# A change to a kernel

A Trainium2 kernel in raw Bass. Each change is traced through the code before it is run; then its result is given, and at the end why.

## The inputs

From the reference program:

~~~python
D_MODEL = 1024
BATCH = 1
SEQ = 256
DEPTH = 1
DA_HEADS = 8
DA_HEAD_DIM = 64
DA_V_DIM = 2 * DA_HEAD_DIM
DA_QK_W = DA_HEADS * 2 * DA_HEAD_DIM
DA_V_W = DA_HEADS * DA_V_DIM
Q_BLOCK = 128
DIL_PAIRS = ((128, 1), (512, 4), (2048, 16))
DIL_HEADS_PER_GROUP = 4
DIL_HEADS = DIL_HEADS_PER_GROUP * len(DIL_PAIRS)
DIL_HEAD_DIM = 64
DIL_W = DIL_HEADS * DIL_HEAD_DIM
DIL_OUT_W = DIL_HEADS_PER_GROUP * DIL_HEAD_DIM
N_BRANCH = 2
IN_COLS = 2 * DA_QK_W + DA_V_W + 3 * DIL_W + N_BRANCH * D_MODEL
ROPE_THETA = 500000.0
ROT_DIM = 16
D_FF = 2816
EPS = 1e-6
NEG = -1e30
N_META = 16
D_HY = 512
HY_GROUPS = 8
HY_SHORT = 3
HY_EMB = 33
HY_BANDS = (HY_EMB - 1) // 2
HY_FFN = 64
HY_TARGET = 1e-2
HY_DECAY_HI = 0.3
HY_DECAY_LO = 1.5
D_RG = 1024
RG_HEADS = 8
RG_HEAD_DIM = D_RG // RG_HEADS
RG_CONV = 4
RG_C = 8.0
PEER_HEADS = 8
N_KEYS = 128
N_EXPERTS = N_KEYS * N_KEYS
D_KEY = 256
D_HALF = D_KEY // 2
PEER_TOPK = 16
PEER_CHUNK = 16
D_IN = 3 * D_HY + 2 * D_RG + 2 * D_MODEL
def setup_inputs(seed=0):
    out = dict(first_inputs(seed))
    for name, value in second_inputs(seed + 1).items():
        if name != "x":
            out[name + "_2"] = value
    return out
def setup_inputs(seed=0):
    import zlib
    import numpy as np
    out = dict(_drawn_inputs(seed))
    spreads = {}
    factors = {'g_final_2': 8.287,
     'g_mix_2': 2.815,
     'b_gate_2': 7.675,
     'hy_conv_b_2': 2.895,
     'hy_b1_2': 2.889,
     'hy_freq_2': 8.0,
     'rg_gate_b_2': 27.47,
     'g_ffn_2': 30.728,
     'rg_conv_b_2': 6.03}
    for name, (base, spread) in spreads.items():
        noise = np.random.default_rng([zlib.crc32(name.encode()), seed]).standard_normal(out[name].shape)
        drawn = base * np.exp(spread * noise) if base else spread * noise
        out[name] = __import__('jax').numpy.asarray(drawn.astype(out[name].dtype))
    for name, factor in factors.items():
        out[name] = (out[name] * factor).astype(out[name].dtype)
    return out
~~~

## The kernel

This version passes the check below. Parts that the changes do not touch are left out, as marked.

~~~python
import math
from contextlib import ExitStack
import numpy as np
import concourse.bass as bass
from concourse import mybir
F32 = mybir.dt.float32
F32R = mybir.dt.float32r
I32 = mybir.dt.int32
U32 = mybir.dt.uint32
BF16 = mybir.dt.bfloat16
ALU = mybir.AluOpType
ACT = mybir.ActivationFunctionType
AX = mybir.AxisListType
P = 128
D = 1024
KT = D // P
T = 256
# ... lines 18 to 21 left out
EPS = 1e-6
DA_H = 8
# ... lines 24 to 61 left out
    by, hi, lo, before, slot = [], [], [], [], []
# ... lines 63 to 107 left out
LT = [(0, P), (P, P), (2 * P, NM)]
# ... lines 109 to 118 left out
def build(nc, x_d, meta_d, pos_d, stream_d, cols_d, w1_d, w2_d, w3_d, zt_d, decay_d, dft_d, idft_d, mask_d, sq_d, keys_d, out_d):
    with ExitStack() as ctx:
# ... lines 121 to 134 left out
        ident, swap, ones = square[:, 0, :], square[:, 1, :], square[:, 2, :]
# ... lines 136 to 138 left out
        sub_root_t, sub_rstd_t = stat[:, 0, 16:32], stat[:, 1, 16:32]
# ... lines 140 to 156 left out
        ps = ctx.enter_context(nc.psum_tensor("ps", [P, 8, 512], F32))
# ... lines 158 to 208 left out
        first = s.at
# ... lines 210 to 228 left out
        s = Space(arena, first + 4 * T)
        oa = s.take(DA_H, T)
        s.take(DA_H, T)
        merged = s.take(KT, T)
# ... lines 233 to 277 left out
        chunk_done = sem("chunk_done")
# ... lines 279 to 305 left out
        qk_ready = sem("qk_ready")
        va_copied, vd_copied, gate_copied = sem("va_copied"), sem("vd_copied"), sem("gate_copied")
        da_scores, da_nbias, da_exp, da_mixed = sem("da_scores"), sem("da_nbias"), sem("da_exp"), sem("da_mixed")
        da_turned, da_tcopied, da_out, ot_ready = sem("da_turned"), sem("da_tcopied"), sem("da_out"), sem("ot_ready")
        dl_scores, dl_nbias, dl_exp, dl_prob = sem("dl_scores"), sem("dl_nbias"), sem("dl_exp"), sem("dl_prob")
        dl_turned, dl_tcopied, dl_out, od_ready = sem("dl_turned"), sem("dl_tcopied"), sem("dl_out"), sem("od_ready")
        sub_sq, sub_sum, sub_var, sub_std, oa_ready = sem("sub_sq"), sem("sub_sum"), sem("sub_var"), sem("sub_std"), sem("oa_ready")
        sg_ready, merged_ready = sem("sg_ready"), sem("merged_ready")
        rg_tap, hy_tap, rg_sig, ix_ready = sem("rg_tap"), sem("hy_tap"), sem("rg_sig"), sem("ix_ready")
        rgg_copied, gg_gelu, gl_sig, rg_square = sem("rgg_copied"), sem("gg_gelu"), sem("gl_sig"), sem("rg_square")
        hy_conv, rg_conv, vx_ready = sem("hy_conv"), sem("rg_conv"), sem("vx_ready")
        vt_turned, vt_ready, spec_ready, ys_ready = sem("vt_turned"), sem("vt_ready"), sem("spec_ready"), sem("ys_ready")
        conv_out, hy_ready = sem("conv_out"), sem("hy_ready")
        rg_gated, rg_tanh, rg_den, rg_sqrt, rg_ready, decay_ready = (
            sem("rg_gated"), sem("rg_tanh"), sem("rg_den"), sem("rg_sqrt"), sem("rg_ready"), sem("decay_ready"))
        merged2_ready = sem("merged2_ready")
        lam_e, sp_ready, rg_rate = sem("lam_e"), sem("sp_ready"), sem("rg_rate")
        pq_copied, sc_out, sc_copied = sem("pq_copied"), sem("sc_out"), sem("sc_copied")
        cv_ready, ce_ready, ew_ready, ew_turned, ewt_ready = (
            sem("cv_ready"), sem("ce_ready"), sem("ew_ready"), sem("ew_turned"), sem("ewt_ready"))
        sel_ready, g_token, g_copied, g_gated, late_gated = sem("sel_ready"), sem("g_token"), sem("g_copied"), sem("g_gated"), sem("late_gated")
        gelu_ready, peer_act = sem("gelu_ready"), sem("peer_act")
        xt_turned, xt_ready, xt_added = sem("xt_turned"), sem("xt_ready"), sem("xt_added")
        half_out, part_out = sem("half_out"), sem("part_out")
        tok_summed, tok_std, tok_rstd = sem("tok_summed"), sem("tok_std"), sem("tok_rstd")
        tok_scaled, tok_scaled_act, tok_turned, out_act, out_dve = sem("tok_scaled"), sem("tok_scaled_act"), sem("tok_turned"), sem("out_act"), sem("out_dve")
        stored = sem("stored")
# ... lines 333 to 343 stand in the diff
        def ffn_up(base, j):
            return base + (1 if j == 0 else 3 * j)
        def ffn_down(base, j):
            return base + (3 * FT - 1 if j == FT - 1 else 3 * j + 4)
        def hi_part(c):
            if c >= START["experts"]:
                return peer_hi[:, SLOT[c], :]
            if SLOT[c] >= 2 * NW:
                return low_hi[:, SLOT[c] - 2 * NW, :]
            return main_hi[:, SLOT[c], :] if SLOT[c] < NW else more_hi[:, SLOT[c] - NW, :]
        def qk_bank(n):
            return ps[:, (4, 5, 2, 3, 0, 1)[n] if n < 6 else (4, 5, 3, 0)[(n - 6) % 4], :]
        def mix_bank(n):
            return ps[:, 4 + n % 4, 0:T]
        def in2_bank(n):
            return ps[:, (4, 5, 2, 3, 0, 1)[n % 6], :]
        def side_bank(n):
            return ps[:, (6, 7, 4, 5)[n % 4], :]
        def wq_bank(n):
            return ps[:, (1, 3)[n] if n < 2 else 4 + n % 2, :]
        def squares_at(n):
            return squared if n in (0, 2, 4) else sq
        def running(n, w):
            return squares_at(n)[:, 0, 0:w] if n in (2, 4, 6) else ps[:, 6, 512 - L:512 - L + w]
        def later(n, i, step):
            return i * step + n if step else n
        def expert_u(e):
# ... lines 371 to 433 left out
        def _(pool):
# ... lines 435 to 445 left out
            def ffn(base, first):
                for r in range(first, 4):
# ... lines 448 to 453 left out
            nc.gpsimd.memset(eps_half, 4.0 * EPS).then_inc(eps_set, 1)
            pool.wait_ge(eps_set, 1)
            nc.gpsimd.memset(eps_full, EPS).then_inc(eps_set, 1)
# ... lines 457 to 506 left out
        def _(act_e):
# ... lines 508 to 516 left out
            def root(n, w, half=False):
                act_e.wait_ge(ssq_ready, sums_before(n) + 1)
                for p, c in token_tiles(w):
                    ins = A(root_t[0:p, c], ps[0:p, 6, c], ACT.Sqrt, scale=(4.0 if half else 1.0) / D, bias=(eps_half if half else eps_full)[0:p, :])
                ins.then_inc(std_ready, 1)
            def sqrt_table():
                A(spare, eps_full, ACT.Sqrt)
# ... lines 524 to 526 left out
            def token_roots(f, base):
                def summed(n, src, into):
                    A(squares_tok[:, n, :], src, ACT.Square, accum_out=into).then_inc(tok_summed, 1)
                    if n:
                        act_e.wait_ge(tok_summed, 3 * f + n + 1)
                        act_e.wait_ge(part_ready, 2 * f + n)
                        A(root_t[:, n - 1:n], into, ACT.Sqrt, scale=4.0 / D, bias=sums_of[:, n - 1, 2:3]).then_inc(tok_std, 1)
# ... lines 534 to 557 left out
            sqrt_table()
# ... lines 559 to 626 left out
            sqrt_table()
# ... lines 628 to 660 left out
                    for q in range(2):
                        A(da_p[:, hd % 2, 2 * c + q, :], ps[:, 2 * (hd % 2) + c, q * T:(q + 1) * T], ACT.Exp,
                          bias=small[:, 48 + 8 * (hd % 2) + 2 * c + q:49 + 8 * (hd % 2) + 2 * c + q],
                          accum_out=small[:, 80 + 8 * (hd % 2) + 2 * c + q:81 + 8 * (hd % 2) + 2 * c + q]).then_inc(da_exp, 1)
            da_exps(0)
            for hd in range(DA_H):
                if hd + 1 < DA_H:
                    da_exps(hd + 1)
                hi_to(START["gates"] + hd + 3)
                act_e.wait_ge(da_turned, hd + 1)
                if hd >= 2:
                    act_e.wait_ge(da_out, hd - 1)
                A(da_at[:, hd % 2, :], ps[:, 6, :], ACT.Copy).then_inc(da_tcopied, 1)
            def dl_exps(j):
                act_e.wait_ge(dl_nbias, 2 * (j + 1))
                o = 98 + 10 * (j % 2)
                for q in range(2):
                    A(dl_p[j % 2][:, :, q, :], dl_p[j % 2][:, :, q, :], ACT.Exp, bias=small[:, o + q:o + 1 + q],
                      accum_out=small[:, o + 6 + q:o + 7 + q]).then_inc(dl_exp, 1)
            def dl_copy(j):
                act_e.wait_ge(dl_turned, j + 1)
                if j >= 2:
                    act_e.wait_ge(dl_out, j // 2)
                A(dl_pt[j % 2][:, :, :, :].rearrange("p a b c -> p a (b c)"), ps[:, 3 * (j % 2):3 * (j % 2) + 3, :], ACT.Copy).then_inc(dl_tcopied, 1)
            act_e.wait_ge(da_out, DA_H)
            A(ot[:, DA_H - 1, :], ps[:, 7, 0:T], ACT.Copy).then_inc(ot_ready, 1)
            for pair in range(DIL_H // 2):
# ... lines 688 to 693 stand in the diff
                if pair == 0:
                    act_e.wait_ge(dl_scores, 2)
                    for hd in range(DA_H):
                        act_e.wait_ge(ot_ready, hd + 1)
# ... lines 698 to 705 stand in the diff
            hi_to(START["proj_a"] + 2)
            act_e.wait_ge(gate_copied, 13)
            A(sg[:, 0:13, :], sg[:, 0:13, :], ACT.Sigmoid).then_inc(sg_ready, 1)
            act_e.wait_ge(gate_copied, 2 * KT)
            A(sg[:, 13:16, :], sg[:, 13:16, :], ACT.Sigmoid).then_inc(sg_ready, 1)
            for n in range(KT):
                hi_to(START["proj_a"] + n + 3)
                act_e.wait_ge(merged_ready, n + 1)
                A(merged_parts[:, 0, n, :], mix_bank(n), ACT.Copy).then_inc(merged_hi, 1)
            for n in range(KT):
                hi_to(START["out1"] + n + 4)
                if n == KT - 2:
                    sqrt_table()
                act_e.wait_ge(chunk_done, START["out1"] + n + 1)
                squared_in(3, n, out1_bank(n))
                if n == KT - 1:
                    root(3, T)
                A(h[:, n, 0:T], out1_bank(n), ACT.Copy, scale=col("g_post_mix", n)).then_inc(gy_ready, 1)
            for k in range(KT):
                act_e.wait_ge(x_ready, KT + k + 1)
                scaled_hi(4, k, "g_pre_ffn2")
            hi_to(START["ffn2"] + 4)
            root(4, T)
            ffn(1, START["ffn2"])
            sqrt_table()
            hi_to(START["rgx"] + 2)
# ... lines 732 to 787 left out
            for d in range(2):
                act_e.wait_ge(rg_den, d + 1)
                A(m_g[d][:, :, :], m_g[d][:, :, :], ACT.Sqrt).then_inc(rg_sqrt, 1)
# ... lines 791 to 809 left out
            for k in range(KT):
                hi_to(START["out2"] + k + 3)
                if k == KT - 1:
                    sqrt_table()
# ... lines 814 to 890 left out
            sqrt_table()
# ... lines 892 to 900 left out
            for n, (t, b) in enumerate(((0, 0), (0, 1), (1, 1))):
                act_e.wait_ge(xt_added, (1, 2, 4)[n])
                A(sq_out[:, n, :], x_tok[:, t, b * 512:(b + 1) * 512], ACT.Square, accum_out=sum_t[:, t, b:b + 1]).then_inc(tok_summed, 1)
                if n:
                    act_e.wait_ge(tok_summed, 6 + n + 1)
                    act_e.wait_ge(part_out, t + 1)
                    A(root_t[:, t:t + 1], sum_t[:, t, 1:2], ACT.Sqrt, scale=1.0 / D, bias=sum_t[:, t, 2:3]).then_inc(tok_std, 1)
# ... lines 908 to 911 left out
        def _(dve):
# ... lines 913 to 961 left out
            def residual_by_token(f, base, name):
# ... lines 963 to 966 left out
                V.tensor_scalar(sums_of[:, 0, 2:3], sums_of[:, 0, 0:1], 4.0 / D, 4.0 * EPS, ALU.mult, ALU.add).then_inc(part_ready, 1)
# ... lines 968 to 970 left out
                V.tensor_scalar(sums_of[:, 1, 2:3], sums_of[:, 1, 0:1], 4.0 / D, 4.0 * EPS, ALU.mult, ALU.add).then_inc(part_ready, 1)
# ... lines 972 to 1040 left out
            def ffn(f, base):
                def one(n, done, buf):
# ... lines 1043 to 1045 left out
                    V.tensor_tensor(both, both, rstd_out[:, 0:T].unsqueeze(1).to_broadcast([P, 2, T]), ALU.mult).then_inc(scaled, 1)
# ... lines 1047 to 1084 left out
            def between(n):
                if n in (7, 10, 13):
                    m = (n - 7) // 3
                    tn = LT[m][1]
# ... lines 1089 to 1148 left out
            def gate_scale(n):
                dve.wait_ge(chunk_done, START["gates"] + n + 1)
                V.tensor_tensor(sg[:, n, :], gate_bank(n), rstd_out[:, 0:T], ALU.mult).then_inc(gate_copied, 1)
# ... lines 1152 to 1168 left out
            for hd in range(DA_H):
# ... lines 1170 to 1174 left out
                gate_scale(hd)
# ... lines 1176 to 1178 left out
                dve.wait_ge(dl_scores, j // 2 + 1)
                if j >= 2:
                    dve.wait_ge(dl_turned, j - 1)
                p, o = dl_p[j % 2], 98 + 10 * (j % 2)
                for g in range(3):
                    link(V.tensor_tensor(p[:, g, :, :], ps[:, 3 * (j % 2) + g, :].rearrange("p (q k) -> p q k", q=2), mask[:, g, :, :], ALU.add))
                for q in range(2):
                    V.tensor_reduce(small[:, o + q:o + 1 + q], p[:, :, q, :], AX.XY, ALU.max, negate=True).then_inc(dl_nbias, 1)
            def dl_probs(j):
                dve.wait_ge(dl_exp, 2 * (j + 1))
                p, o = dl_p[j % 2], 98 + 10 * (j % 2)
                link(V.reciprocal(small[:, o + 8:o + 10], small[:, o + 6:o + 8]))
                for q in range(2):
                    V.tensor_scalar(p[:, :, q, :], p[:, :, q, :], small[:, o + 8 + q:o + 9 + q], None, ALU.mult).then_inc(dl_prob, 1)
            def dl_take(pair):
                dve.wait_ge(dl_out, pair + 1)
                V.tensor_copy(odt[:, pair, :], ps[:, 7, 0:T]).then_inc(od_ready, 1)
            dl_max(0)
            gate_scale(DA_H)
            dl_max(1)
            gate_scale(DA_H + 1)
            dl_probs(0)
            dl_probs(1)
            gate_scale(DA_H + 2)
            gate_scale(DA_H + 3)
            gate_scale(DA_H + 4)
            dl_max(2)
# ... lines 1206 to 1220 stand in the diff
                dve.wait_ge(oa_hi, hd + 1)
                low_part(oa_parts, oa, hd).then_inc(oa_lo, 1)
            gate_scale(15)
            dve.wait_ge(sg_ready, 2)
            dve.wait_ge(chunk_done, START["proj_a"])
            def merged_low(n):
                dve.wait_ge(merged_hi, n + 1)
                V.tensor_tensor(merged_parts[:, 1, n, :], mix_bank(n), merged_parts[:, 0, n, :].bitcast(F32), ALU.subtract).then_inc(merged_lo, 1)
            for n in range(KT):
                link(V.tensor_tensor(merged[:, n, :], acc(n), sg[:, 8 + n, :], ALU.mult))
            for n in range(KT):
                dve.wait_ge(chunk_done, START["proj_a"] + n + 1)
                link(V.tensor_tensor(mix_bank(n), mix_bank(n), sg[:, n, :], ALU.mult))
                V.tensor_tensor(mix_bank(n), merged[:, n, :], mix_bank(n), ALU.add).then_inc(merged_ready, 1)
                if n:
                    merged_low(n - 1)
            merged_low(KT - 1)
            add_squares(3)
            residual(3)
            add_squares(4, lambda k: scaled_lo(2, k - 3, "g_pre_ffn2") if k >= 3 else None)
            for k in range(KT - 3, KT):
                scaled_lo(2, k, "g_pre_ffn2")
            lo(START["ffn2"] + 4)
            keep_rstd(4)
            ffn(1, START["ffn2"])
            residual_by_token(1, START["ffn2"], "g_post_ffn2")
# ... lines 1247 to 1290 left out
            def rate(d):
# ... lines 1292 to 1294 left out
                V.tensor_tensor(r_g[d][:, :, :], r_g[d][:, :, :], small[:, 160 + 8 * d:168 + 8 * d].unsqueeze(2).to_broadcast([P, RT, tokens]), ALU.mult).then_inc(rg_rate, 1)
# ... lines 1296 to 1436 left out
            for t in range(2):
                link(V.tensor_copy(tif[:, t, :, :], tiu[:, t, :, :]))
                pair = tv[:, t, :, :].rearrange("p (h c) k -> p h c k", c=2)
                for i0, i1, js, at in ROWS:
                    ins = V.tensor_tensor(cand[:, t, :, at:at + (i1 - i0) * js].rearrange("p h (i j) -> p h i j", j=js),
                                          pair[:, :, 0, i0:i1].unsqueeze(3).to_broadcast([P, PH, i1 - i0, js]),
                                          pair[:, :, 1, 0:js].unsqueeze(2).to_broadcast([P, PH, i1 - i0, js]), ALU.add)
# ... lines 1444 to 1446 left out
                V.tensor_tensor(ew[:, 2, t, :].rearrange("p (h k) -> p h k", k=TOPK), cv[:, t, :, :],
                                cv[:, t, :, 0:1].to_broadcast([P, PH, TOPK]), ALU.subtract).then_inc(cv_ready, 1)
# ... lines 1449 to 1451 left out
            link(V.tensor_copy(every.rearrange("p i k h -> p i (k h)"), io16.unsqueeze(2).to_broadcast([P, TOPK, PH * TOPK])))
# ... lines 1453 to 1466 left out
            for t in range(2):
                keyf = tif[:, t, :, :].rearrange("p (h c) k -> p c k h", c=2)
                link(V.tensor_copy(key_b[:, t, :].rearrange("p (c k h) -> p c k h", c=2, k=TOPK), keyf))
                for c in range(2):
                    spot = spot_b[:, c, t, :].rearrange("p (k h) -> p k h", h=PH)
                    key = key_b[:, t, :].rearrange("p (c k h) -> p c k h", c=2, k=TOPK)[:, c, :, :]
                    link(V.tensor_tensor(hot, spot.unsqueeze(1).to_broadcast([P, TOPK, TOPK, PH]), every, ALU.is_equal))
                    link(V.tensor_tensor(hot, hot, key.unsqueeze(2).to_broadcast([P, TOPK, TOPK, PH]), ALU.mult))
# ... lines 1475 to 1481 left out
            V.tensor_tensor(wts, wts, small[:, 208:224].unsqueeze(2).to_broadcast([P, 2 * PH, TOPK]), ALU.mult).then_inc(ew_ready, 1)
# ... lines 1483 to 1492 left out
            def of_pair(tokens, n, wide):
                return tokens[:, 8 * n:8 * n + 8].unsqueeze(2).to_broadcast([P, 8, wide])
            def tables(n):
                V.tensor_tensor(place_hot[n % 2], iota[:, 0:16].unsqueeze(1).to_broadcast([P, 8, 16]), of_pair(first_place, n, 16), ALU.is_equal)
                link(V.tensor_tensor(row_hot, iota[:, 0:8].unsqueeze(1).to_broadcast([P, 8, 8]), of_pair(first_row, n, 8), ALU.is_equal))
                link(V.tensor_tensor(row_weight[n % 2], row_hot, of_pair(weight, n, 8), ALU.mult))
            def select(q):
# ... lines 1500 to 1503 left out
                V.tensor_tensor(second, iota.unsqueeze(1).to_broadcast([P, 4, NK]), second_key[:, 4 * q:4 * q + 4].unsqueeze(2).to_broadcast([P, 4, NK]), ALU.is_equal)
                hot = place_hot[q // 2 % 2][:, t, :].unsqueeze(2).to_broadcast([P, 4, 8, 16])
                row = row_weight[q // 2 % 2][:, t, :].unsqueeze(3).to_broadcast([P, 4, 8, 16])
# ... lines 1507 to 1591 left out
            def part_of(t, b):
                V.tensor_scalar(sum_t[:, t, 2:3], sum_t[:, t, b:b + 1], 1.0 / D, EPS, ALU.mult, ALU.add).then_inc(part_out, 1)
# ... lines 1594 to 1626 left out
        def _(pe):
            M = nc.tensor.matmul
            def land(c):
                pe.wait_ge(landed[c % NS], 16 * (c // NS + 1))
            def tile_whole(c, out, rhs, nk, slot_cols):
                land(c)
                for k in range(nk):
                    ins = M(out, ring[:, c % NS, slot_cols + k * P:slot_cols + (k + 1) * P], rhs(k), start=(k == 0), stop=(k == nk - 1))
                return ins
            def low(c, i=0, step=0):
                pe.wait_ge(lo_pool if BY[c] == "pool" else lo_dve, later(LO[c], i, step))
            def product(out, c, cols_at, parts, start, stop):
                w_hi, w_lo = hi_part(c)[:, cols_at:cols_at + P], ring_lo[:, c % NS, cols_at:cols_at + P]
                M(out, w_hi, parts[0], start=start, stop=False, skip_group_check=True)
                M(out, w_hi, parts[1], start=False, stop=False, skip_group_check=True)
                return M(out, w_lo, parts[0], start=False, stop=stop, skip_group_check=True)
            def tile(c, out, parts, ready=None, beside=None):
                low(c)
                for k in range(KT):
                    if ready:
                        pe.wait_ge(ready[0], ready[1] + k + 1)
                    ins = product(out, c, k * P, parts(k), k == 0, k == KT - 1)
                    if beside:
                        if k == KT - 1:
                            ins.then_inc(chunk_done, 1)
                        beside(k)
                return ins
            def h_real(k):
                return h_parts[0][:, k, NM:L], h_parts[1][:, k, NM:L]
# ... lines 1656 to 1662 stand in the diff
                pe.wait_ge(sq_added, added_before(n) + KT - 1 - (n in LAST_APART))
                for t, (t0, tn) in enumerate(LT[0:2] if w == T else LT):
                    ins = M(ps[0:tn, 6, t:t + 1], squares_at(n)[:, 0, t0:t0 + tn], ones[:, 0:1], start=(t == 0), stop=n not in LAST_APART, skip_group_check=True)
                if n in LAST_APART:
                    pe.wait_ge(sq_ready, KT * (sums_before(n) + 1))
                    for t, (t0, tn) in enumerate(LT[0:2]):
                        ins = M(ps[0:tn, 6, t:t + 1], squares_at(n)[:, KT - 1, t0:t0 + tn], ones[:, 0:1], start=False, stop=True, skip_group_check=True)
                ins.then_inc(ssq_ready, 1)
            def spread_rstd(n, w=T):
                pe.wait_ge(rstd_ready, sums_before(n) + 1)
                for t, (t0, tn) in enumerate(LT[0:2] if w == T else LT):
                    ins = spread(ps[:, 7, t0:t0 + tn], rstd_t[0:tn, t:t + 1], tn)
                ins.then_inc(rstd_spread, 1)
            def warm_up(n, bank=6):
                for _ in range(n):
                    M(ps[:, bank, T:T + P], ident, ident, start=True, stop=True)
            def opening(first, outs, begins, parts, hi_sem, lo_sem, seen, n=None, late=(0, 0, 0, 0), w=T, sum_at=None, spread_at=None, spread_low=KT - 1):
                for step in range(KT + max(late)):
                    if step < KT:
                        pe.wait_ge(hi_sem, seen + step + 1)
                    for m, out in enumerate(outs):
                        c, k = first + m, step - late[m]
                        if not 0 <= k < KT:
                            continue
                        if k == 0:
                            low(c)
                        M(out, hi_part(c)[:, k * P:(k + 1) * P], parts(k)[0], start=(k == 0 and begins[m]), stop=False, skip_group_check=True)
                        M(out, ring_lo[:, c % NS, k * P:(k + 1) * P], parts(k)[0], start=False, stop=False, skip_group_check=True)
# ... lines 1691 to 1696 left out
                for pair in range(0, len(outs), 2):
                    for k in range(KT):
                        pe.wait_ge(lo_sem, seen + k + 1)
                        for m in (pair, pair + 1):
                            ins = M(outs[m], hi_part(first + m)[:, k * P:(k + 1) * P], parts(k)[1], start=False, stop=(k == KT - 1), skip_group_check=True)
                            if k == KT - 1:
                                ins.then_inc(chunk_done, 1)
                        if n is not None and pair == 0 and spread_at is None and k == spread_low:
                            spread_rstd(n, w)
            pe.wait_ge(warm_set, 1)
            for _ in range(13):
                M(ps[:, 7, 0:T], warm[:, 0:P], warm, start=True, stop=True)
            def ffn(f, base):
# ... lines 1710 to 1725 left out
                def first(j, buf, i=0, step=0):
                    half(j, buf, 0, i, step)
                    half(j, buf, 1, i, step)
                def second(j, buf, begin, end, i=0, step=0):
                    c = ffn_down(base, j)
                    low(c, i, step)
                    for t in range(2):
                        a_hi, a_lo = (part[:, buf, t * P:(t + 1) * P] for part in ffn_act)
                        for b in range(2):
                            w_hi, w_lo = (part[:, b * 512:(b + 1) * 512] for part in (hi_part(c), ring_lo[:, c % NS, :]))
                            M(by_token(t, b), a_hi, w_hi, start=begin, stop=False)
                            M(by_token(t, b), a_hi, w_lo, start=False, stop=False)
                            ins = M(by_token(t, b), a_lo, w_hi, start=False, stop=end)
# ... lines 1739 to 1741 left out
                def turn(m, i=0, step=0):
                    pe.wait_ge(act_ready, i * 2 + (f * FT + m - 1) if step else f * FT + m - 1)
                    first(m, m % 2, i, 2 * step)
# ... lines 1745 to 1756 left out
                if f == 0:
# ... lines 1758 to 1761 left out
                    M(ps[0:FW, 7, 0:L], w1[0:2 * HB + 1, :], zt[0:2 * HB + 1, :], start=True, stop=True).then_inc(flt_pe, 1)
# ... lines 1763 to 1765 left out
                    M(ps[0:FW, 7, 0:L], w2[0:FW, :], hdn[0:FW, :], start=True, stop=True).then_inc(flt_pe, 1)
# ... lines 1767 to 1774 left out
            def turn_back(f):
                for n, (t, b) in enumerate(((0, 0), (1, 0), (0, 1), (1, 1))):
                    pe.wait_ge(*((y_scaled, 3 * f + n + 1) if n < 3 else (y_scaled_act, f + 1)))
                    for k in range(4 * b, 4 * b + 4):
                        ins = nc.tensor.transpose(turned_x(k)[:, t * P:(t + 1) * P], y_tok[:, t, k * P:(k + 1) * P], ident)
# ... lines 1780 to 1783 left out
            def between(n):
# ... lines 1785 to 1787 left out
                if n in (8, 11, 14):
                    m = (n - 8) // 3
                    t0, tn = LT[m]
# ... lines 1791 to 1794 left out
                    for d in range(2):
                        where = slice(0, P) if m < 2 else end_rows(d)
                        positions = slice(m, T, 2) if m < 2 else slice(T, L)
                        ins = M(ps[where, 1 + d, :], hdn[0:FW + 1, positions], w3[0:FW + 1, d * HY:(d + 1) * HY], start=True, stop=True)
                    ins.then_inc(flt_pe, 1)
                if n in (17, 20):
# ... lines 1801 to 1803 left out
                    for odd in range(2):
                        M(ps[:, 1 + odd, :], dft[:, odd, d, 0:P], src[:, odd, :], start=True, stop=False)
                    for odd in range(2):
                        rows = end_rows(2 * odd + d)
                        ins = M(ps[:, 1 + odd, :], dft_end[rows, 0:P], src[rows, 2, :], start=False, stop=True)
                    ins.then_inc(flt_pe, 1)
                if n == 23:
                    pe.wait_ge(flt_k, 10)
                    for m in range(3):
                        for d, src in ((0, ksum), (1, kdif)):
                            rows = slice(0, P) if m < 2 else end_rows(d)
                            table = dft[:, m, d, P:FW_T] if m < 2 else dft_end[rows, P:FW_T]
                            ins = M(ps[end_rows(d), 1 + d, :], table, src[rows, m, :], start=(m == 0), stop=(m == 2))
# ... lines 1817 to 1819 left out
            M(ps[:, 1, 0:2], ones, small[:, 0:2], start=True, stop=True).then_inc(lam_sum, 1)
# ... lines 1821 to 1826 left out
                tile(START["qk"] + n, qk_bank(n)[:, 0:T], h_real).then_inc(chunk_done, 1)
                for m in range(turned, min(turned + 2, n)):
                    between(m + 1)
                    turned = m + 1
            pe.wait_ge(flt_k, 12)
            pe.wait_ge(qk_ready, 26)
            for name, width, b0 in (("va", D, 0), ("vd", 3 * DIL_H * DH, 4)):
                if b0:
                    pe.wait_ge(qk_ready, 28)
                for k in range(KT):
                    c = START[name] + k
                    low(c)
                    for t in range(2):
                        tokens = slice(NM + t * P, NM + (t + 1) * P)
                        for n in range(2):
                            w = min(512, width - 512 * n)
                            for m, (a, b) in enumerate(((0, hi_part(c)), (0, ring_lo[:, c % NS, :]), (1, hi_part(c)))):
                                ins = M(ps[:, b0 + 2 * t + n, 0:w], h_parts[a][:, k, tokens], b[:, n * 512:n * 512 + w], start=(k == 0 and m == 0), stop=(k == KT - 1 and m == 2))
                    ins.then_inc(chunk_done, 1)
            pe.wait_ge(va_copied, 4)
            def da_score(hd):
                if hd >= 2:
                    pe.wait_ge(da_exp, 4 * (hd - 1))
                for c in range(2):
                    r0 = DH * c
                    for q in range(2):
                        ins = M(ps[:, 2 * (hd % 2) + c, q * T:(q + 1) * T], qk[r0:r0 + DH, hd, q * P:(q + 1) * P], qk[r0:r0 + DH, 8 + hd, :], start=True, stop=True)
# ... lines 1854 to 1860 stand in the diff
            def da_values(hd):
                pe.wait_ge(da_tcopied, hd + 1)
                if hd:
                    pe.wait_ge(ot_ready, hd)
                for kt in range(2):
                    ins = M(ps[:, 7, 0:T], va[:, kt, hd * P:(hd + 1) * P], da_at[:, hd % 2, kt * T:(kt + 1) * T], start=(kt == 0), stop=(kt == 1))
                ins.then_inc(da_out, 1)
            da_score(0)
            for hd in range(DA_H):
                if hd + 1 < DA_H:
                    da_score(hd + 1)
                if hd == 0:
                    pe.wait_ge(vd_copied, 4)
                gate_tile(hd)
                if hd:
                    da_values(hd - 1)
                pe.wait_ge(da_mixed, 2 * (hd + 1))
                for kt in range(2):
                    for q in range(2):
                        ins = nc.tensor.transpose(ps[:, 6, kt * T + q * P:kt * T + (q + 1) * P], da_a[:, hd % 2, q, kt * P:(kt + 1) * P], ident)
                ins.then_inc(da_turned, 1)
            def dl_score(pair):
                if pair:
                    pe.wait_ge(dl_tcopied, 2 * pair)
                else:
                    pe.wait_ge(gate_copied, DA_H)
                for g in range(3):
                    for q in range(2):
                        for r in range(2):
                            r0, n = DH * r, (DIL_H * g + 2 * pair) // 2
                            ins = M(ps[:, 3 * r + g, q * T:(q + 1) * T], qk[r0:r0 + DH, 16 + n, q * P:(q + 1) * P], qk[r0:r0 + DH, 22 + n, :], start=True, stop=True)
                ins.then_inc(dl_scores, 1)
            def head_sums(hd):
                pe.wait_ge(sub_sq, hd + 1)
                if hd == 0:
# ... lines 1896 to 1904 stand in the diff
                    for kt in range(2):
                        for q in range(2):
                            ins = nc.tensor.transpose(ps[:, 3 * (j % 2) + g, kt * T + q * P:kt * T + (q + 1) * P], dl_p[j % 2][:, g, q, kt * P:(kt + 1) * P], ident)
                ins.then_inc(dl_turned, 1)
# ... lines 1909 to 1915 stand in the diff
                    for r in range(2):
                        r0, g, kt = DH * r, n // 2, n % 2
                        at = (DIL_H * g + 2 * pair + r) * DH
                        ins = M(ps[r0:r0 + DH, 7, 0:T], vd[:, kt, at:at + DH], dl_pt[r][:, g, kt, :], start=(n == 0), stop=(n == 5), skip_group_check=True)
                ins.then_inc(dl_out, 1)
            dl_score(0)
            da_values(DA_H - 1)
            gate_tile(DA_H)
            pe.wait_ge(ot_ready, DA_H)
            gate_tile(DA_H + 1)
            gate_tile(DA_H + 2)
            gate_tile(DA_H + 3)
            dl_turn(0)
            dl_turn(1)
# ... lines 1930 to 1949 stand in the diff
                ins = tile_whole(c, acc(n), lambda k: odt[:, k, :], 2, (n % 4) * 2 * P)
                if n % 4 == 3:
                    ins.then_inc(chunk_done, 1)
            for n in range(KT):
                if n >= 4:
                    pe.wait_ge(merged_lo, n - 3)
                elif n == 2:
                    pe.wait_ge(gate_copied, 16)
                tile(START["proj_a"] + n, mix_bank(n), lambda k: (oa_parts[:, 0, k, :], oa_parts[:, 1, k, :]), (oa_lo, 0) if n == 0 else None).then_inc(chunk_done, 1)
            def merged_of(k):
                return merged_parts[:, 0, k, :], merged_parts[:, 1, k, :]
            pe.wait_ge(merged_ready, 1)
            opening(START["out1"], [out1_bank(0), out1_bank(1)], (True, True), merged_of, merged_hi, merged_lo, 0)
            for n in range(2, KT):
                if n >= 4:
                    pe.wait_ge(gy_ready, n - 3)
                tile(START["out1"] + n, out1_bank(n), merged_of).then_inc(chunk_done, 1)
            warm_up(4, 5)
            sum_of(3)
            warm_up(2, 5)
            spread_rstd(3)
            warm_up(6)
            ffn(1, START["ffn2"])
            turn_back(1)
            opening(START["rgx"], [in2_bank(m)[:, 0:L] for m in range(4)], (True,) * 4, lambda k: (early_rgx[0][:, k, :], early_rgx[1][:, k, :]),
                    early_hi, early_lo, 0, 6, (0, 0, KT, KT), L, KT + 1, KT + 6)
            for n in range(4, RT):
# ... lines 1977 to 1985 left out
            for d in range(2):
                w = L if d == 0 else T
                for g in range(2):
                    c = START["rggate"] + 2 * d + g
                    land(c)
                    for t in range(RT):
# ... lines 1992 to 1998 left out
                        M(side_bank(n)[:, 0:w], ring[:, c % NS, t * P:(t + 1) * P], xc[d][:, t, :], start=True, stop=True).then_inc(rg_gated if t < RT - 1 else chunk_done, 1)
                    if d == 0 and g == 0:
                        pe.wait_ge(vx_ready, HYT)
                        for n, (t0, tn) in enumerate(LT):
                            positions = slice(n, T, 2) if n < 2 else slice(T, L)
                            for c in range(HYT):
                                ins = nc.tensor.transpose(ps[0:tn, n, c * P:(c + 1) * P], hu[:, c, positions], ident)
                            ins.then_inc(vt_turned, 1)
            def spectrum(n):
                if n == 0:
                    pe.wait_ge(vt_ready, 6)
                    for odd in range(2):
                        for d in range(2):
                            M(ps[:, 2 * odd + d, :], dft[:, odd, d, 0:P], vt(odd), start=True, stop=False)
                    for odd in range(2):
                        for d in range(2):
                            rows = end_rows(2 * odd + d)
                            ins = M(ps[:, 2 * odd + d, :], dft_end[rows, 0:P], vt(2)[rows, :], start=False, stop=True)
                else:
                    pe.wait_ge(ys_ready, 2)
                    for m in range(3):
                        for d in range(2):
                            rows = slice(0, P) if m < 2 else end_rows(d)
                            table = dft[:, m, d, P:FW_T] if m < 2 else dft_end[rows, P:FW_T]
                            ins = M(ps[end_rows(d), d, :], table, vt(m)[rows, :], start=(m == 0), stop=(m == 2))
                ins.then_inc(spec_ready, 1)
            def conv_back(c):
# ... lines 2026 to 2030 left out
                M(out.rearrange("p (a t) -> p a t", a=2), ys[0:3 * NM, 2, 0, at], idft_end[0:3 * NM, :].rearrange("p (t a) -> p a t", a=2), start=True, stop=False)
                for odd in range(2):
                    for d in range(2):
                        ins = M(out[:, odd * P:(odd + 1) * P], ys[:, odd, d, at], idft[:, d, odd:T:2], start=False, stop=(odd == 1 and d == 1))
# ... lines 2035 to 2070 left out
            warm_up(6, 5)
            sum_of(7)
            warm_up(2, 5)
            pe.wait_ge(x_ready, 32)
            spread_rstd(7)
            warm_up(4, 5)
            def key_scores(n):
# ... lines 2078 to 2083 left out
                for t in range(2):
                    ins = M(ps[:, 2 * t + g % 2, (n % 4) * P:(n % 4 + 1) * P], pq[:, n, t * P:(t + 1) * P], keys[:, n, :], start=True, stop=True)
# ... lines 2086 to 2097 left out
            def first(e, i=0, step=0):
# ... lines 2099 to 2103 left out
            def bank_product(e, c, t, b, begin, end):
                a_hi, a_lo = (part[:, e % 3, t * P:(t + 1) * P] for part in peer_part)
                w_hi, w_lo = (part[:, b * 512:(b + 1) * 512] for part in (hi_part(c), ring_lo[:, c % NS, :]))
                M(by_token(t, b), a_hi, w_hi, start=begin, stop=False)
                M(by_token(t, b), a_hi, w_lo, start=False, stop=False)
                return M(by_token(t, b), a_lo, w_hi, start=False, stop=end)
# ... lines 2110 to 2117 left out
            def turn_tokens(t):
                if t:
                    pe.wait_ge(xt_ready, 2)
                for k in range(KT):
                    ins = nc.tensor.transpose(ps[:, 6 + k // 4, k % 4 * P:(k % 4 + 1) * P], x[:, k, NM + t * P:NM + (t + 1) * P], ident)
                ins.then_inc(xt_turned, 1)
            first(0)
            first(1)
            with pe.Fori(0, N_EARLY // 6 - 1) as i:
                for m in range(2, 8):
                    pe.wait_ge(gelu_ready, i * 6 + (m - 1))
                    first(m, i, 6)
            for e in range(N_EARLY - 4, N_EARLY):
                pe.wait_ge(gelu_ready, e - 1)
                first(e)
            pe.wait_ge(ew_ready, 1)
            for n in range(3):
                for t in range(2):
                    ins = nc.tensor.transpose(ps[:, 1 + n, t * P:(t + 1) * P], ew[:, n, t, :], ident)
                ins.then_inc(ew_turned, 1)
            def four(q):
# ... lines 2139 to 2141 left out
                for m in range(4):
                    ins = M(quad_bank(q)[:, m * P:(m + 1) * P], sels[q % 2][0][:, m, :], sels[q % 2][1][:, m, :], start=True, stop=True)
                ins.then_inc(g_token, 1)
            for q in range(QUADS + 1):
                for e in range(up_to(q - 1), up_to(q)):
                    pe.wait_ge(gelu_ready, e - 1)
                    first(e)
# ... lines 2149 to 2157 left out
                    second(m, i=i, step=6, los=3)
            turn_tokens(0)
            first(NA)
            first(NA + 1)
            second(NA)
            turn_tokens(1)
            with pe.Fori(0, N_PAIRS - 1) as i:
                for m in range(2, 8):
                    pe.wait_ge(gelu_ready, i * 6 + (NA + m - 1))
                    first(NA + m, i, 6)
                    second(NA + m - 1, i=i, step=6)
            for e in range(NK - 6, NK - 1):
                pe.wait_ge(gelu_ready, e - 1)
                first(e)
                second(e - 1)
            pe.wait_ge(gelu_ready, NK - 2)
            first(NK - 1)
            def piece_of(e, t, b):
                return bank_product(e, base + expert_v(e), t, b, False, e == NK - 1)
            low(base + expert_v(NK - 2))
            pe.wait_ge(peer_act, NK - 1)
            for t, b in ((0, 0), (0, 1), (1, 0)):
                piece_of(NK - 2, t, b)
            low(base + expert_v(NK - 1))
            pe.wait_ge(peer_act, NK)
            piece_of(NK - 1, 0, 0).then_inc(y_done, 1)
            piece_of(NK - 1, 0, 1).then_inc(y_done, 1)
# ... lines 2185 to 2192 stand in the diff
                        ins = nc.tensor.transpose(turned_back(t, b, j), x_tok[:, t, k * P:(k + 1) * P], ident)
                    ins.then_inc(tok_turned, 1)
def _by_tile(w, t=P):
    k, n = w.shape
    return w.reshape(k // P, P, n // t, t).transpose(2, 1, 0, 3).reshape(n // t, P, -1)
def _by_row(w):
    return w.reshape(w.shape[0] // P, P, w.shape[1])
def _stream(i):
    def lagged(first, second):
        out = [first[0]]
        for j in range(1, len(second)):
            out += [first[j], second[j - 1][None]]
        return out + [second[-1][None]]
    def mlp(gu, down):
        up = _by_tile(gu)
        return lagged([np.stack([up[j], up[FT + j]]) for j in range(FT)], _by_row(down))
    w = i["w_in"][0]
    cuts = np.cumsum([0, D, D, D, 768, 768, 768, D, D])
    qa, ka, va, qd, kd, vd, ga, gb = (w[:, a:b] for a, b in zip(cuts[:-1], cuts[1:]))
    w2 = i["w_in_2"][0]
    cuts = np.cumsum([0, HY, HY, HY, D, D, 2 * D])
    x0, x1, v, rx, rg, gl = (w2[:, a:b] for a, b in zip(cuts[:-1], cuts[1:]))
    pad = np.zeros((D, D - 768), np.float32)
    u = i["peer_u_2"][0].reshape(NK, NK, KT, P).transpose(0, 3, 2, 1).reshape(NK, P, D)
    vv = i["peer_v_2"][0].reshape(NK, NK, D)
    parts = (
        mlp(i["w_gu1"][0], i["w_down1"][0])
# ... lines 2220 to 2254 left out
def _constants():
# ... lines 2256 to 2278 left out
    sq = np.stack([np.eye(P, dtype=f32), swap, np.ones((P, P), f32)], 1)
# ... lines 2280 to 2304 left out
~~~

## The check

Each version is built for the chip and then run in the instruction-level simulator with its race detector on. The run must end, and the outputs must be finite and agree with the reference within bounds. A version can fail by a data race, a semaphore race, a deadlock, NaN or inf, wrong values, a read of memory that it has not written, or a refusal by the build. The simulator fills memory that was never written with NaN and refuses most reads of bytes that still belong to an earlier tile. The race detector takes semaphore waits and drains, with what follows from them, as order. Queue order serves between TensorE's matmuls and transposes, except in the row-tile case below; on another engine it does not order a compute instruction's write after an earlier compute instruction's read, whatever the distance. It also counts as data races, when nothing orders them, two engines on one PSUM bank and 32-partition quadrant, reads included; two matmuls from different row tiles of one tiling mode into one bank and quadrant; and two Pool instructions in which different Q7 cores both read or both write the same 16 partitions, the cores being counted from each operand's start partition. A wait on an engine's compute instruction covers its earlier compute instructions. Most reads of SBUF or PSUM bytes last written under another tensor's name are refused, padding included.

## Change 1, to the kernel above

~~~diff
--- before.py
+++ after.py
@@ -333,11 +333,15 @@
         N_SMALL, N_CONST = 5, 18
         def acc(n):
             return ps[:, n // 2, (n % 2) * T:(n % 2 + 1) * T]
+        def head_sum(c):
+            return ps[:, 7, c:c + 1] if c < DA_H else ps[:, 6, T + c:T + c + 1]
         def token_tiles(w):
             return ((P, slice(0, 2)), (NM, slice(2, 3)))[:1 if w == T else 2]
         def rstd(w):
             return ps[:, 7, 0:w]
         def gate_bank(n):
+            if n == 14:
+                return ps[:, 7, T:2 * T]
             return ps[:, 4 + n % 2 if n < DA_H else 7 if n in (9, 11) else 6, 0:T]
         def real(buf, k):
             return buf[:, k, NM:L]
@@ -688,6 +692,10 @@
                 for j in (2 * pair, 2 * pair + 1):
                     dl_exps(j)
                     hi_to(START["gates"] + DA_H + 3 + j + pair)
+                if pair:
+                    sqrt_table()
+                    act_e.wait_ge(sub_var, 2)
+                    A(sub_root_t, sub_root_t, ACT.Sqrt).then_inc(sub_std, 1)
                 for j in (2 * pair, 2 * pair + 1):
                     hi_to(min(START["gates"] + DA_H + 5 + j + pair, START["proj_b"] - 1))
                     dl_copy(j)
@@ -698,8 +706,6 @@
                         A(merged[:, hd, :], ot[:, hd, :], ACT.Square).then_inc(sub_sq, 1)
                     act_e.wait_ge(dl_out, 1)
                     A(odt[:, 0, :], ps[:, 7, 0:T], ACT.Copy).then_inc(od_ready, 1)
-            act_e.wait_ge(sub_var, 1)
-            A(sub_root_t, sub_root_t, ACT.Sqrt).then_inc(sub_std, 1)
             for hd in range(DA_H):
                 act_e.wait_ge(oa_ready, hd + 1)
                 A(oa_parts[:, 0, hd, :], oa[:, hd, :], ACT.Copy).then_inc(oa_hi, 1)
@@ -1206,15 +1212,17 @@
             dl_max(3)
             dl_probs(2)
             dl_probs(3)
-            gate_scale(DA_H + 5)
             dve.wait_ge(sub_sum, 1)
             f = (1.0 - LAMBDA_INIT) ** -2
-            V.tensor_scalar(sub_root_t, ps[:, 7, 0:2 * DA_H], f / P, f * EPS, ALU.mult, ALU.add).then_inc(sub_var, 1)
+            V.tensor_scalar(sub_root_t[:, 0:DA_H], ps[:, 7, 0:DA_H], f / P, f * EPS, ALU.mult, ALU.add).then_inc(sub_var, 1)
+            V.tensor_scalar(sub_root_t[:, DA_H:2 * DA_H], ps[:, 6, T + DA_H:T + 2 * DA_H], f / P, f * EPS, ALU.mult, ALU.add).then_inc(sub_var, 1)
+            gate_scale(DA_H + 5)
             dve.wait_ge(sub_std, 1)
             V.reciprocal(sub_rstd_t, sub_root_t).then_inc(sub_rstd, 1)
             gate_scale(14)
-            dl_take(1)
             for hd in range(DA_H):
+                if hd == DA_H - 1:
+                    dl_take(1)
                 dve.wait_ge(sub_spread, hd // 2 + 1)
                 V.scalar_tensor_tensor(oa[:, hd, :], ot[:, hd, :], col("g_subln"), acc(hd), ALU.mult, ALU.mult).then_inc(oa_ready, 1)
             for hd in range(DA_H):
@@ -1656,7 +1664,7 @@
             def h_all(k):
                 return h_parts[0][:, k, :], h_parts[1][:, k, :]
             def spread(out, column, tn):
-                return M(out, column.to_broadcast([tn, P]), ident[0:tn, 0:tn], start=True, stop=True)
+                return nc.tensor.transpose(out, column.to_broadcast([tn, P]), ident[0:tn, 0:tn])
             def sum_of(n, w=T):
                 if n:
                     pe.wait_ge(std_ready, sums_before(n))
@@ -1854,7 +1862,7 @@
                 ins.then_inc(da_scores, 1)
             def gate_tile(n, beside=None):
                 if n >= 2:
-                    pe.wait_ge(gate_copied, n - 1 if n < DA_H or DA_H < n < 13 else n)
+                    pe.wait_ge(gate_copied, n - 1 if n < DA_H or DA_H < n < 13 or n > 13 else n)
                 ins = tile(START["gates"] + n, gate_bank(n), h_real, None, beside)
                 if not beside:
                     ins.then_inc(chunk_done, 1)
@@ -1896,9 +1904,11 @@
                     pe.wait_ge(od_ready, 1)
                 for t in range(2):
                     c = 2 * hd + t
-                    ins = M(ps[:, 7, c:c + 1], merged[:, hd, t * P:(t + 1) * P], ones[:, 0:1], start=True, stop=True)
+                    ins = M(head_sum(c), merged[:, hd, t * P:(t + 1) * P], ones[:, 0:1], start=True, stop=True)
                 if hd == DA_H - 1:
                     ins.then_inc(sub_sum, 1)
+            def sums_beside(first):
+                return lambda k: head_sums(first + k // 2) if k % 2 else None
             def dl_turn(j):
                 pe.wait_ge(dl_prob, 2 * (j + 1))
                 for g in range(3):
@@ -1909,7 +1919,7 @@
             def dl_values(pair):
                 pe.wait_ge(dl_tcopied, 2 * (pair + 1))
                 if pair:
-                    pe.wait_ge(sub_var, 1)
+                    pe.wait_ge(gate_copied, 15)
                 else:
                     pe.wait_ge(gate_copied, DA_H + 4)
                 for n in range(6):
@@ -1930,20 +1940,21 @@
             gate_tile(DA_H + 4)
             dl_score(1)
             dl_values(0)
-            gate_tile(DA_H + 5, head_sums)
+            gate_tile(DA_H + 5, sums_beside(0))
+            gate_tile(14, sums_beside(4))
             dl_turn(2)
             dl_turn(3)
-            gate_tile(14)
-            dl_values(1)
+            gate_tile(15)
             pe.wait_ge(sub_rstd, 1)
+            pe.wait_ge(dl_tcopied, 4)
             for hd in range(DA_H):
                 for t in range(2):
                     c = 2 * hd + t
                     ins = spread(acc(hd)[:, t * P:(t + 1) * P], sub_rstd_t[:, c:c + 1], P)
                 if hd % 2:
                     ins.then_inc(sub_spread, 1)
+            dl_values(1)
             pe.wait_ge(od_ready, DIL_H // 2)
-            gate_tile(15)
             pe.wait_ge(oa_ready, DA_H)
             for n in range(KT):
                 c = START["proj_b"] + n // 4
@@ -2185,8 +2196,11 @@
             piece_of(NK - 2, 1, 1).then_inc(chunk_done, 1)
             piece_of(NK - 1, 1, 0).then_inc(y_done, 1)
             piece_of(NK - 1, 1, 1).then_inc(chunk_done, 1)
+            warm_up(8, 7)
             for t in range(2):
                 for b in range(2):
+                    if t and not b:
+                        warm_up(5, 7)
                     pe.wait_ge(*((tok_scaled_act, t + 1) if b == t else (tok_scaled, t + 1)))
                     for j in range(4):
                         k = 4 * b + j
~~~

### Trace

1. Hunks in order.
- H1: `head_sum(c)`: bank 7 column c for c<8, bank 6 column 256+c otherwise (264..271). `gate_bank(14)` becomes `ps[:, 7, 256:512]`.
- H2, H3: the ACT Sqrt of `sub_root_t` moves before the pair-1 `dl_copy`, waits `sub_var` 2, with `sqrt_table()` in front.
- H4: DVE variance becomes two reads (bank 7, bank 6); `gate_scale(13)` moves after them; `dl_take(1)` moves to hd 7.
- H5: `spread` becomes a transpose.
- H6: `gate_tile` waits `gate_copied` n-1 for n>13.
- H7: `head_sums` writes `head_sum(c)`; new `sums_beside`.
- H8: `dl_values(1)` waits `gate_copied` 15 instead of `sub_var` 1.
- H9: PE order is now gate 13, gate 14, `dl_turn(2)`, `dl_turn(3)`, gate 15, spreads, `dl_values(1)`; new wait `dl_tcopied` 4.
- H10: `warm_up(8, 7)` and `warm_up(5, 7)` at the end, writing `ps[:, 7, 256:384]`.

2. Banks of the gate tiles: 8→6, 9→7, 10→6, 11→7, 12→6, 13→6, 14→7 (upper half), 15→6. Waits on `gate_copied`: n=12 waits 11, n=13 waits 13, n=14 waits 13, n=15 waits 14. DVE scales the gates in order, so `gate_copied` = n+1 after `gate_scale(n)`.

3. Gate 13, bank 6 columns 0:256. It waits 13, which means `gate_scale(12)` has read bank 6. Beside it, k=1,3,5,7 run `head_sums(0..3)`, c=0..7, bank 7 columns 0..7. Do these `start=True` matmuls clear the group's bits? They are in bank 7 and the group is in bank 6, so they do not. `head_sums(0)` waits `od_ready` 1, the ACT copy of `ps[:, 7, 0:T]`, so that read is finished first. `chunk_done` rises on the k=7 product, before `head_sums(3)`.

4. Gate 14, bank 7 columns 256:512. Its k=0 `start=True` follows `head_sums(3)` in PE order. The Trainium skill, "PSUM — Partial Sum Buffer", states that such a matmul clears bits over the bank but leaves the data, so columns 0..7 survive. Beside it run `head_sums(4..7)`, c=8..15, into bank 6 columns 264..271. They clear bank 6's bits after group 13 is closed, and its data stays. Group 14 in bank 7 is untouched. Does DVE read bank 6 meanwhile? `gate_scale(13)` now follows `dve.wait_ge(sub_sum, 1)`, and `sub_sum` rises on the last matmul of `head_sums(7)`, which covers the earlier PE instructions, group 14 included. The variance reads of banks 7 and 6 therefore find both quiet, and the column map `0:8` and `264:272` matches c.

5. Gate 15, bank 6. Wait `gate_copied` 14 is `gate_scale(13)`, which covers the earlier DVE variance read of bank 6. Closed by that wait. `gate_scale(15)` comes at the end behind its `chunk_done` wait. Bank 6 is next written by `mix_bank(2)`, behind `pe.wait_ge(gate_copied, 16)`.

6. `dl_values(1)` writes bank 7 columns 0:256. `gate_copied` 15 is `gate_scale(14)`, later on DVE than the variance read of bank 7, so both reads are covered. `dl_take(1)` waits `dl_out` 2, and its `od_ready` 2 follows ACT's increment through `sub_sum`. The following PE work targets `acc(n)`, banks 0–3, after `od_ready` 2 and `oa_ready` 8.

7. Deadlock question. PE: `head_sums` need `sub_sq` and `od_ready` 1. ACT gives these after `dl_copy(0)`, `dl_copy(1)`, `dl_scores` 2 and `dl_out` 1, all earlier on PE. ACT pair 1: `dl_exps(2)`, `dl_exps(3)` need DVE `dl_max(3)`, which is before the `sub_sum` wait. ACT then waits `sub_var` 2, which DVE gives after `dl_probs(3)` and `sub_sum`.
 - Gate 14 needs its weights' parts. For j=0,1 of pair 0, `hi_to` reaches gates+11, +12, then +13 and +14 before the copies, so gate 14's high part precedes the squares. The low part's producer is left out.
 - Pair 1 reaches gates+14, +15 after the exps, before the `sub_var` wait, which serves gate 15. Whether `hi_to(gates+15)` waits on a ring slot freed by a later PE step is in left-out lines; this call stands where it stood before, and PE now finishes gate 14 earlier.
 - `dl_turn(2)`, `dl_turn(3)` need `dl_prob` 6 and 8, given before `sub_sum`. ACT's `dl_copy(2)`, `dl_copy(3)` follow the Sqrt and need `dl_turned` 3, 4 and `dl_out` 1. They raise `dl_tcopied` to 4, which PE awaits after gate 15.
 - DVE hd 0..6 need `sub_spread` up to 4, and `dl_take(1)` needs `dl_values(1)`, which needs `gate_copied` 15, already given.
 No cycle in the printed lines.

8. Spreads into `acc(hd)`, banks 0–3. `dl_copy(2)` reads banks 0–2 and `dl_copy(3)` banks 3–5; the new `pe.wait_ge(dl_tcopied, 4)` replaces the wait that `dl_values(1)` used to supply. Does DVE read a bank that PE is still writing? `sub_spread` m+1 rises after hd=2m+1, which completes bank m, and PE moves on to bank m+1 while DVE reads bank m. Banks 4, 5 are reused by `mix_bank` later, also after that wait.

9. The Sqrt. `sub_var` has two increments from DVE in queue order, and the wait on 2 is the full count. The reciprocal waits `sub_std` 1. `sqrt_table()` writes `spare` once more from ACT; the previous write was on the same engine, with many waits on later ACT increments by other engines between them, and ACT's own waits on those engines after that. No printed line reads `spare`.

10. The transpose in `spread`. The input is `column.to_broadcast([tn, P])`, shape [tn, 128]; the output is `ps[:, 7, t0:t0+tn]` or an `acc` slice, shape [128, tn]; the identity is [tn, tn]. The Trainium skill, "TensorE: Matmul & The Clock Gate", gives a transpose as `in.T @ identity`, the product the old matmul formed: out[p, j] = column[j]. For tn=NM (w=L) the shapes are [NM,128] to [128,NM], consistent. The Trainium skill, "PSUM — Partial Sum Buffer", states that transposes write the input dtype uncast; `stat` receives Sqrt and reciprocal results, and its declaration, with that of `rstd_t`, is left out. On a zero-step operand in transpose mode the Trainium skill does not say. The printed shapes give no ground for a refusal.

11. End warm-ups, bank 7 columns 256:384, all quadrants. Who else uses bank 7? `turn_tokens` writes banks 6, 7, read under `xt_ready`; `turn_tokens(1)` lies before a loop of expert steps gated on `gelu_ready`. `warm_up(8, 7)` follows the last pieces, while other engines read `by_token` banks. `warm_up(5, 7)` runs after the t=0 transposes, while `turned_back(0, b, j)` is being read. A collision needs `by_token`, `turned_back` or the late expert accumulators in bank 7; these definitions are left out. Four `by_token` banks plus the outputs need not include bank 7, and the printed lines show no late reader there.

12. Weighing. Every printed access in banks 6 and 7 is ordered. The riskiest is `head_sums(4..7)` writing bank 6 while gate 13 is unread, closed by `dve.wait_ge(sub_sum, 1)` ahead of `gate_scale(DA_H + 5)`. Open points are the end warm-ups in bank 7 (a race if, in a hidden layout, another engine uses it with nothing ordering the two) and the broadcast transpose (a build refusal). Neither fault is shown by printed lines, so a pass is expected.

Verdict before the run: it passes the check (chance of passing: 70 in 100).

### Result

The version passed the check. It also gave the right result on a Trainium2 chip.

## Why change 1 passed

A near version failed with a data race:

~~~text
PsumBankConflict: PSUM bank conflict (core 0): DVE READ(ps) and the earlier PE WRITE(ps) both use PSUM bank 6, partitions 0-31, and nothing orders them: the earlier instruction is PE instruction #2760 and engine DVE is only synchronized with PE instructions through #2726.
Prior Instruction I-9050 :  PE Matmult out=[dt.float32@ps_set+3343:[[4096, 128], [1, 1]]] in=[dt.float32@square_set+256:[[384, 128], [1, 1]], dt.float32@arena_set+9344:[[32768, 128], [1, 128]]] start_tensor_calc=True stop_tensor_calc=True tile_size=(128, 128) tile_position=(0, 0)  update:S[sub_sum]++1
[cut]
~~~

From that version to this one:

~~~diff
--- before.py
+++ after.py
@@ -1213,9 +1213,9 @@
             dl_probs(2)
             dl_probs(3)
-            gate_scale(DA_H + 5)
             dve.wait_ge(sub_sum, 1)
             f = (1.0 - LAMBDA_INIT) ** -2
             V.tensor_scalar(sub_root_t[:, 0:DA_H], ps[:, 7, 0:DA_H], f / P, f * EPS, ALU.mult, ALU.add).then_inc(sub_var, 1)
             V.tensor_scalar(sub_root_t[:, DA_H:2 * DA_H], ps[:, 6, T + DA_H:T + 2 * DA_H], f / P, f * EPS, ALU.mult, ALU.add).then_inc(sub_var, 1)
+            gate_scale(DA_H + 5)
             dve.wait_ge(sub_std, 1)
             V.reciprocal(sub_rstd_t, sub_root_t).then_inc(sub_rstd, 1)
@@ -1920,5 +1920,5 @@
                 pe.wait_ge(dl_tcopied, 2 * (pair + 1))
                 if pair:
-                    pe.wait_ge(sub_var, 2)
+                    pe.wait_ge(gate_copied, 15)
                 else:
                     pe.wait_ge(gate_copied, DA_H + 4)
~~~

The tightest place is PSUM bank 6. `gate_bank(13)` is `ps[:, 6, 0:T]`, and `gate_tile(14, sums_beside(4))` now writes `head_sum(8..15)` into the same bank, columns 264..271, before DVE has read gate 13. `gate_scale(13)` itself waits only for `chunk_done` of gate 13, which rises before those sums. The passing version puts `gate_scale(DA_H + 5)` after `dve.wait_ge(sub_sum, 1)`; `sub_sum` rises on the last head-sum matmul.

The near version had that call ahead of the wait. The message names the PE side, I-9050 with `update:S[sub_sum]++1`, at offset 3343 = 6·512 + 271, which is `head_sum(15)`. DVE was synchronized only through #2726, short of #2760. The DVE read is cut off, but the count fits `gate_scale(13)`: after the gate 13 product that raises `chunk_done` come 2 matmuls of `head_sums(3)`, 24 products of gate 14 and 8 head sums, and 34 = 2760 - 2726. The other hunk, `gate_copied` 15 in `dl_values(1)`, orders `gate_scale(14)`'s read of bank 7 and does not bear on this message. In the kernel before the change the call also stood ahead of the wait, but all head sums then went to bank 7.

The rule comes from the message and agrees with the Trainium skill, "PSUM — Partial Sum Buffer": two engines on one bank and quadrant collide even at disjoint columns, and a colliding read mostly returns wrong data.

The trace in hindsight. Step 4 decided it: it placed c=8..15 in bank 6, columns 264..271, and closed the read of gate 13 with `dve.wait_ge(sub_sum, 1)`; step 12 named this the riskiest access, the one the near version broke. Step 7 rested on left-out lines for `hi_to` and the low parts, step 10 on the left-out dtypes of `stat` and `rstd_t`, step 11 on the left-out `by_token` and `turned_back` and a guess that bank 7 has no late reader. The pass settles these for the check: no deadlock, no refusal of the broadcast transpose, no conflict from `warm_up(8, 7)` or `warm_up(5, 7)`. The chip run gave the right result.

To carry over. When small matmul outputs are moved into free columns of a PSUM bank that still holds an unread tile, check that the tile's reader waits on a semaphore raised after the last of those matmuls; the tile's own completion count does not cover them, and disjoint columns do not help.
